# A change to a kernel

A Trainium2 kernel in raw Bass. Each change is traced through the code before it is run; then its result is given, and at the end why.

## The inputs

From the reference program:

~~~python
D_MODEL = 1024
BATCH = 1
SEQ = 512
DEPTH = 2
CHUNK = 64
EPS = 1e-6
D_RNN = 1536
RNN_BLOCKS = 16
BLOCK_W = D_RNN // RNN_BLOCKS
CONV_WIDTH = 4
LRU_C = 8.0
HEAD_DIM = 64
N_Q_HEADS = D_MODEL // HEAD_DIM
N_KV_HEADS = 2
GROUP = N_Q_HEADS // N_KV_HEADS
WINDOW = 128
WINDOW_CHUNKS = WINDOW // CHUNK
KEYS_PER_BLOCK = WINDOW_CHUNKS * CHUNK
NEG_INF = -1e30
D_FF = ((8 * D_MODEL // 3 + 255) // 256) * 256
kernel_name = "yoco_rglru_swa_sink_alibi_sandwich"
_drawn_inputs = setup_inputs
def setup_inputs(seed: int = 0) -> dict:
    key = jax.random.key(seed)
    ks = jax.random.split(key, 24)
    n_a = DEPTH // 2
    n_b = DEPTH - n_a
    f32 = jnp.float32
    nrm = lambda k, shape, fan: jax.random.normal(k, shape, f32) * fan ** -0.5
    gain = lambda k, shape: 1.0 + 0.05 * jax.random.normal(k, shape, f32)
    a0 = jax.random.uniform(ks[9], (n_a, D_RNN), f32, 0.9, 0.999)
    sig = a0 ** (1.0 / LRU_C)
    return {
        "x": jax.random.normal(ks[0], (BATCH, SEQ, D_MODEL), f32),
        "a_w_in": nrm(ks[1], (n_a, D_MODEL, 2 * D_RNN), D_MODEL),
        "a_conv_w": nrm(ks[2], (n_a, CONV_WIDTH, D_RNN), CONV_WIDTH),
        "a_conv_b": 0.01 * jax.random.normal(ks[3], (n_a, D_RNN), f32),
        "a_w_rg": nrm(ks[4], (n_a, RNN_BLOCKS, BLOCK_W, BLOCK_W), BLOCK_W),
        "a_b_rg": 0.01 * jax.random.normal(ks[5], (n_a, RNN_BLOCKS, BLOCK_W), f32),
        "a_w_ig": nrm(ks[6], (n_a, RNN_BLOCKS, BLOCK_W, BLOCK_W), BLOCK_W),
        "a_b_ig": 0.01 * jax.random.normal(ks[7], (n_a, RNN_BLOCKS, BLOCK_W), f32),
        "a_lam": jnp.log(sig / (1.0 - sig)),
        "a_w_out": nrm(ks[8], (n_a, D_RNN, D_MODEL), D_RNN),
        "kv_norm": gain(ks[10], (D_MODEL,)),
        "w_kv": nrm(ks[11], (D_MODEL, 2 * N_KV_HEADS * HEAD_DIM), D_MODEL),
        "b_w_q": nrm(ks[12], (n_b, D_MODEL, N_Q_HEADS * HEAD_DIM), D_MODEL),
        "b_sinks": jax.random.normal(ks[13], (n_b, N_Q_HEADS), f32),
        "b_w_o": nrm(ks[14], (n_b, N_Q_HEADS * HEAD_DIM, D_MODEL), N_Q_HEADS * HEAD_DIM),
        "ffn_w_gu": nrm(ks[15], (DEPTH, D_MODEL, 2 * D_FF), D_MODEL),
        "ffn_w_down": nrm(ks[16], (DEPTH, D_FF, D_MODEL), D_FF),
        "mix_pre": gain(ks[17], (DEPTH, D_MODEL)),
        "mix_post": gain(ks[18], (DEPTH, D_MODEL)),
        "ffn_pre": gain(ks[19], (DEPTH, D_MODEL)),
        "ffn_post": gain(ks[20], (DEPTH, D_MODEL)),
    }
def setup_inputs(seed=0):
    import zlib
    import numpy as np
    out = dict(_drawn_inputs(seed))
    spreads = {}
    factors = {'a_b_rg': 23.658, 'a_b_ig': 8.0}
    for name, (base, spread) in spreads.items():
        noise = np.random.default_rng([zlib.crc32(name.encode()), seed]).standard_normal(out[name].shape)
        drawn = base * np.exp(spread * noise) if base else spread * noise
        out[name] = __import__('jax').numpy.asarray(drawn.astype(out[name].dtype))
    for name, factor in factors.items():
        out[name] = (out[name] * factor).astype(out[name].dtype)
    return out
~~~

## The kernel

This version passes the check below. Parts that the changes do not touch are left out, as marked.

~~~python
import concourse.bass as bass
from concourse import mybir
from contextlib import ExitStack
F32 = mybir.dt.float32
F32R = mybir.dt.float32r
I32 = mybir.dt.int32
ALU = mybir.AluOpType
ACT = mybir.ActivationFunctionType
AX = mybir.AxisListType
P = 128
D, S, R, FF = 1024, 512, 1536, 2816
DC, RC, FC = D // P, R // P, FF // P
TC = S // P
BW = 96
HD, HEADS, CHUNK = 64, 16, 64
EPS = 1e-6
MASKED = 1e33
W_COLS = 1024
CREDIT = 8
T_IN = 0
T_OUT = T_IN + 32
T_GU = [T_OUT + 16, 0]
T_DN = [T_GU[0] + 44, 0]
T_KV = T_DN[0] + 32
T_Q = T_KV + 4
T_O = T_Q + 8
T_GU[1] = T_O + 8
T_DN[1] = T_GU[1] + 44
DN_K = [6, 5, 6, 5]
DN_AT = [0, 6, 11, 17]
RI_AT = [0, 256, 640 - 128]
RI_PAIRS = [[0, 1], [0, 1, 2], [1, 2]]
RI_COLS = 896
IN_RAW = [0, 1, 2, 3, None, None, 0, 1]
PREP = {"mix": 0, "ffn0": 1, "kv": 2, "q": 3, "ffn1": 4}
SQS = {"mix": 0, "ffn0": 1, "kv": 2, "ffn1": 3}
RES = {"ffn0": 0, "kv": 1, "ffn1": 2, "out": 3}
BLOCK_NORM = {"post_mix0": 0, "post_ffn0": 1, "post_mix1": 2, "post_ffn1": 3}
NORM = {"mix": 0, "post_mix0": 1, "ffn0": 2, "post_ffn0": 3, "kv": 4, "post_mix1": 5, "ffn1": 6, "post_ffn1": 7}
# ... lines 40 to 45 stand in the diff
    def inc(self, ins):
        ins.then_inc(self.sem, 1)
        self.n += 1
        return self.n + self.shift
def repeat(eng, times, count, per_turn, body):
    if times <= 0:
        return
    start = count.n
    with eng.Fori(0, times) as i:
        count.shift = i * per_turn
        body(i)
        assert count.n - start == per_turn, (count.n - start, per_turn)
    count.n, count.shift = start + times * per_turn, 0
def trunk(nc, x, a_w_in, a_conv_w, a_conv_b, a_w_rg, a_b_rg, a_w_ig, a_b_ig, a_lam, a_w_out,
# ... lines 60 to 62 left out
    def sb(name, shape, dt=F32, offset=None):
        n = 4
        for d in shape[1:]:
            n *= d
        if offset is None:
            offset = at["top"]
            at["top"] += (n + 31) // 32 * 32
        at[name] = offset
        return nc.alloc_sbuf_tensor_at(name, shape, dt, offset=offset)
# ... lines 72 to 89 left out
    dist = sb("dist", [P, 3 * CHUNK])
    slopes = sb("slopes", [P, HEADS])
    sinks_in = sb("sinks_in", [P, HEADS])
    sinks = sb("sinks", [P, DC, TC, 2])
    rstd = sb("rstd", [P, S])
# ... lines 95 to 101 left out
    xp = sb("xp", [P, S + 4])
    xc = sb("xc", [P, 3, S])
    xc_hi = sb("xc_hi", [P, 3, S], F32R)
    xc_lo = sb("xc_lo", [P, 3, S], F32R)
    gate = sb("gate", [P, 3, S])
    t_i = sb("t_i", [P, 3, S])
    t_u = sb("t_u", [P, 3, S])
    root = scratch[:, 0:3, :]
    decay = sb("decay", [P, S])
    state = scratch[:, 3, :]
    end_a = at["top"]
    at["top"] = U
    hid_hi = sb("hid_hi", [P, FC, S], F32R)
    hid_lo = sb("hid_lo", [P, FC, S], F32R)
    end_f = at["top"]
    at["top"] = U
    o_hi = sb("o_hi", [P, DC, S], F32R)
# ... lines 119 to 127 stand in the diff
    v_hi = sb("v_hi", [P, TC, P], F32R)
    v_lo = sb("v_lo", [P, TC, P], F32R)
    va_hi = sb("va_hi", [P, TC, P], F32R)
    va_lo = sb("va_lo", [P, TC, P], F32R)
    s_sb = sb("s_sb", [P, 2, TC, 2, 3 * CHUNK])
    p_hi = sb("p_hi", [P, 2, 4 * P], F32R)
    p_lo = sb("p_lo", [P, 2, 4 * P], F32R)
    sm = sb("sm", [P, 2, 6, 2 * TC])
    end_b = at["top"]
    o_tok = sb("o_tok", [P, DC, S], F32, U)
# ... lines 138 to 144 left out
    o_v = b_w_o[0].rearrange("(g c d) n -> g d c n", g=2, d=HD)
# ... lines 146 to 148 left out
    with ExitStack() as ctx:
        banks = [ctx.enter_context(nc.psum_tensor(f"bank{b}", [P, S], F32)) for b in range(6)]
        o_ps = ctx.enter_context(nc.psum_tensor("o_ps", [P, TC, 2, P], F32))
        stat = o_ps[:, 2:4, :, :].rearrange("p j g n -> p (j g n)")
        def sem(name):
            return ctx.enter_context(nc.semaphore(name))
        x_landed = [sem(f"x_landed{c}") for c in range(TC)]
# ... lines 156 to 168 left out
        tiles_done = sem("tiles_done")
# ... lines 170 to 197 left out
        hidlo_ready = sem("hidlo_ready")
        mix_free = sem("mix_free")
        sum_ready = sem("sum_ready")
        dve_steps = sem("dve_steps")
        kv_read = sem("kv_read")
        khi_ready = sem("khi_ready")
# ... lines 204 to 217 stand in the diff
        o_ready = sem("o_ready")
        ohi_ready = sem("ohi_ready")
        olo_ready = sem("olo_ready")
        ot_ready = sem("ot_ready")
        otok_ready = sem("otok_ready")
        block = ctx.enter_context(nc.Block())
        @block.sync
        def _(sp):
            uses = [0, 0, 0, 0]
            def load(t, slot, lag, src, cols, part=(0, P)):
                sp.lower_ap_dma(src)
                sp.wait_ge(w_lo_ready, CREDIT + t - lag + 1)
                dst = raw[part[0]:part[1], slot, 0:cols]
                return sp.dma_start(dst.rearrange("p (k n) -> p k n", n=P), src)
            for c in range(TC):
# ... lines 233 to 240 left out
            sp.dma_start(sinks_in[:, :], b_sinks[0:1, :].broadcast_to([P, HEADS])).then_inc(params_landed, 16)
            sp.wait_ge(zero_ready, 1)
            def group(g):
                t = T_IN + 8 * g
                lags = [2, 2, 6, 8 - 0, None, None, 6, 6]
                for p in range(8):
                    if IN_RAW[p] is None:
# ... lines 248 to 250 left out
                        sp.wait_ge(w_lo_ready, CREDIT + t + p - 8 + 1)
                        for (b, r0, n, k, p0), src in zip(ri_parts, blocks):
                            lo = RI_AT[k] + BW * b
                            sp.dma_start(ri_raw[p0:p0 + n, p - 4, lo:lo + BW], src).then_inc(ri_landed[p - 4], 16)
                    else:
                        half, m = (1, 3 * g + p) if p < 3 else (0, 3 * g + (0, 0, 0, 0, 0, 0, 1, 2)[p])
                        src = win_v[:, :, half, bass.ds(m, 1), :].rearrange("p k o c -> p k (o c)")
                        load(t + p, IN_RAW[p], lags[p], src, W_COLS).then_inc(raw_landed[IN_RAW[p]], 16)
            with sp.Fori(0, 4) as g:
                group(g)
            with sp.Fori(0, 4) as i:
                for s in range(4):
                    m, half = 2 * i + s // 2, s % 2
                    load(T_OUT + 4 * i + s, s, 2 if s < 2 else 4, wout_v[:, 6 * half:6 * half + 6, bass.ds(P * m, P)],
                         6 * P).then_inc(raw_landed[s], 16)
            def ffn(f):
                with sp.Fori(0, FC // 2) as i:
                    for s in range(4):
                        m, up = 2 * i + s // 2, s % 2
                        load(T_GU[f] + 4 * i + s, s, 4, gu_v[f][:, :, up, bass.ds(P * m, P)],
                             W_COLS).then_inc(raw_landed[s], 16)
# ... lines 272 to 278 left out
            with sp.Fori(0, 2) as i:
                for s in range(4):
# ... lines 281 to 283 left out
                    sp.wait_ge(w_lo_ready, CREDIT + T_Q + m - 4 + 1)
# ... lines 285 to 287 left out
            with sp.Fori(0, 2) as i:
                for s in range(4):
# ... lines 290 to 292 left out
                    sp.wait_ge(w_lo_ready, CREDIT + T_O + m - 4 + 1)
# ... lines 294 to 303 left out
        def _(pool):
            steps = Count(pool_steps)
            def then(ins):
                pool.wait_ge(pool_steps, steps.inc(ins))
# ... lines 308 to 319 left out
        def _(act):
            steps = Count(act_steps)
            landed = [0, 0, 0, 0]
            def split_hi(t, slot, raw_slot, count, cols):
                act.wait_ge(raw_landed[raw_slot], 16 * count)
                act.wait_ge(tiles_done, CREDIT + t - 4 + 1)
                nc.scalar.copy(w_hi[:, slot, 0:cols], raw[:, raw_slot, 0:cols]).then_inc(w_hi_ready, 1)
            def split_ri(t, g, slot, which):
                act.wait_ge(ri_landed[which], 96 * (g + 1))
                act.wait_ge(tiles_done, CREDIT + t - 4 + 1)
                nc.scalar.copy(w_hi[:, slot, 0:RI_COLS], ri_raw[:, which, :]).then_inc(w_hi_ready, 1)
            def prep(k, stage, gain_col, dst_hi, squares=True):
                nc.scalar.mul(dst_hi[:, k, :], h[:, k, :], gains[:, gain_col + k:gain_col + k + 1]).then_inc(xhi_ready, 1)
# ... lines 333 to 337 left out
            def root_of_mean(norm):
# ... lines 339 to 342 left out
                nc.scalar.activation(std, stat, ACT.Sqrt, bias=eps[:, 0:1], scale=1.0 / D).then_inc(std_ready, 1)
            act.sem_inc(ri_free, 3)
            act.sem_inc(mix_free, 2)
            act.wait_ge(lam_abs, 1)
            nc.scalar.activation(sp_t[:, 1, :], sp_t[:, 0, :], ACT.Exp, scale=-1.0).then_inc(lam_exp, 1)
            act.wait_ge(params_ready, 1)
            for k in range(DC):
                act.wait_ge(xt_ready, k + 1)
                nc.scalar.copy(h[:, k, :], banks[4 + k % 2][:, :]).then_inc(h_copied, 1)
                act.wait_ge(h_copied, k + 1)
                nc.scalar.mul(x_hi[:, k, :], h[:, k, :], gains[:, G_MIX_PRE + k:G_MIX_PRE + k + 1]).then_inc(xhi_ready, 1)
# ... lines 354 to 360 left out
            def group(g, last=False):
# ... lines 362 to 373 left out
                for p in range(3):
# ... lines 375 to 377 left out
                    nc.scalar.activation(xc[:, p, :], xp[:, 1:S + 1], ACT.Identity, bias=rnn[:, bass.ds(R_CONV_B + c, 1)],
                                         scale=rnn[:, bass.ds(R_CONV_W + c, 1)]).then_inc(tap_ready, 1)
                    act.wait_ge(conv_ready, c + 1)
                    nc.scalar.copy(xc_hi[:, p, :], xc[:, p, :]).then_inc(xchi_ready, 1)
# ... lines 382 to 387 left out
                act.wait_ge(tiles_done, CREDIT + t + 4 + 1)
                for j in range(3):
                    ins = nc.scalar.activation(t_u[:, j, :], banks[3 + j][:, :], ACT.Tanh,
                                               bias=half_b[:, bass.ds(3 * g + j, 1)], scale=0.5)
                    ins.then_inc(ri_free, 1)
                ahead(5)
                act.wait_ge(tiles_done, CREDIT + t + 5 + 1)
                for j in range(3):
                    nc.scalar.activation(t_i[:, j, :], banks[3 + j][:, :], ACT.Tanh,
                                         bias=half_b[:, bass.ds(RC + 3 * g + j, 1)], scale=0.5).then_inc(ri_free, 1)
# ... lines 398 to 418 left out
            def out_chunk(stage, m, par, gain_col, t):
                n = DC * OUTS[stage] + m
                act.wait_ge(tiles_done, CREDIT + t + 1)
# ... lines 422 to 437 left out
            base = [8 + 4, 8 + 4, 4 + 4, 4 + 4]
# ... lines 439 to 445 left out
            def ffn(f, base):
                residual(f"ffn{f}", f"post_mix{f}", G_FFN_PRE + DC * f, x_hi)
                root_of_mean(f"ffn{f}")
                def pairs(i, last=False):
                    for a in range(2):
                        n = FC * f + 2 * i + a
                        for s in (2 * a, 2 * a + 1):
                            slot = (s + 3) % 4
# ... lines 454 to 462 left out
                b2 = [n + FC // 2 for n in base]
                def down(m, par, last=False):
                    for s in range(4):
                        slot = (s + 3) % 4
                        cols = DN_K[slot] * P
                        if last and s > 0:
                            cols = 4 * P if f == 0 else 0
                        if cols:
                            split_hi(T_DN[f] + 4 * m + s + 3, slot, slot, b2[slot] + m + (2 if s > 0 else 1), cols)
                    out_chunk(f"ffn{f}", m, par, G_FFN_POST + DC * f, T_DN[f] + 4 * m + 3)
                def two(i, last=False):
                    down(2 * i, 0)
                    down(2 * i + 1, 1, last)
                repeat(act, DC // 2 - 1, steps, 0, two)
                two(DC // 2 - 1, last=True)
                return [n + DC for n in b2]
            base = ffn(0, base)
# ... lines 480 to 488 stand in the diff
            act.wait_ge(kv_read, 1)
            nc.scalar.copy(k_hi[:, :], kv[:, 0, :]).then_inc(khi_ready, 1)
            act.wait_ge(v_turned, 1)
# ... lines 492 to 555 stand in the diff
                act.wait_ge(ot_ready, k + 1)
                nc.scalar.copy(o_tok[:, k, :], banks[4 + k % 2][:, :]).then_inc(otok_ready, 1)
        @block.vector
        def _(dve):
            v = nc.vector
            steps = Count(dve_steps)
            def then(ins):
                dve.wait_ge(dve_steps, steps.inc(ins))
            def split_lo(t, slot, raw_slot, cols):
                dve.wait_ge(w_hi_ready, t + 1)
                v.tensor_tensor(w_lo[:, slot, 0:cols], raw[:, raw_slot, 0:cols], w_hi[:, slot, 0:cols].bitcast(F32),
                                ALU.subtract).then_inc(w_lo_ready, 1)
            def split_lo_ri(t, slot, which):
                dve.wait_ge(w_hi_ready, t + 1)
                v.tensor_tensor(w_lo[:, slot, 0:RI_COLS], ri_raw[:, which, :], w_hi[:, slot, 0:RI_COLS].bitcast(F32),
                                ALU.subtract).then_inc(w_lo_ready, 1)
            def input_lo(k, stage, gain_col, hi, lo):
                dve.wait_ge(xhi_ready, DC * PREP[stage] + k + 1)
                v.scalar_tensor_tensor(out=lo[:, k, :], in0=h[:, k, :], scalar=gains[:, gain_col + k:gain_col + k + 1],
                                       in1=hi[:, k, :].bitcast(F32), op0=ALU.mult, op1=ALU.subtract).then_inc(x_ready, 1)
            def reciprocal_of_root(norm):
                dve.wait_ge(std_ready, NORM[norm] + 1)
                v.reciprocal(rstd[:, :], std).then_inc(rstd_ready, 1)
                dve.wait_ge(rstd_ready, NORM[norm] + 1)
# ... lines 580 to 587 stand in the diff
            then(v.tensor_copy(rnn[:, :], banks[1][:, 0:R_ROWS]))
            lam = rnn[:, R_LAM:R_LAM + RC]
            v.tensor_scalar(half_b[:, :], rnn[:, R_BRG:R_BRG + 2 * RC], 0.5, None, ALU.mult)
            v.tensor_scalar(sp_t[:, 3, :], lam, -1.0, 0.0, ALU.mult, ALU.max)
            then(v.tensor_scalar(sp_t[:, 2, :], lam, -1.0, None, ALU.mult))
            v.tensor_tensor(sp_t[:, 0, :], sp_t[:, 2, :], lam, ALU.max).then_inc(lam_abs, 1)
            dve.wait_ge(lam_exp, 1)
            then(v.tensor_scalar(sp_t[:, 0, :], sp_t[:, 1, :], 2.0, None, ALU.add))
            then(v.reciprocal(sp_t[:, 0, :], sp_t[:, 0, :]))
            then(v.tensor_tensor(sp_t[:, 1, :], sp_t[:, 1, :], sp_t[:, 0, :], ALU.mult))
            then(v.tensor_tensor(sp_t[:, 2, :], sp_t[:, 1, :], sp_t[:, 1, :], ALU.mult))
            then(v.tensor_scalar(sp_t[:, 0, :], sp_t[:, 2, :], 1.0 / 15, 1.0 / 13, ALU.mult, ALU.add))
            for n in (11, 9, 7, 5, 3, 1):
                then(v.tensor_tensor(sp_t[:, 0, :], sp_t[:, 0, :], sp_t[:, 2, :], ALU.mult))
                then(v.tensor_scalar(sp_t[:, 0, :], sp_t[:, 0, :], 1.0 / n, None, ALU.add))
            then(v.tensor_tensor(sp_t[:, 0, :], sp_t[:, 0, :], sp_t[:, 1, :], ALU.mult))
            then(v.tensor_scalar(sp_t[:, 0, :], sp_t[:, 0, :], 2.0, None, ALU.mult))
            then(v.tensor_tensor(sp_t[:, 0, :], sp_t[:, 0, :], sp_t[:, 3, :], ALU.add))
# ... lines 606 to 614 left out
            v.memset(dist[CHUNK:P, 0:CHUNK], MASKED).then_inc(params_ready, 1)
# ... lines 616 to 622 left out
            def group(g, last=False):
# ... lines 624 to 636 left out
                for j in range(3):
                    c = 3 * g + j
                    dve.wait_ge(tiles_done, CREDIT + t + j + 1)
                    v.tensor_tensor(xp[:, 4:S + 4], banks[j][:, :], rstd[:, :], ALU.mult).then_inc(xp_ready, 1)
                    ahead(j)
                    dve.wait_ge(tap_ready, c + 1)
                    for k in range(1, 4):
                        ins = v.scalar_tensor_tensor(out=xc[:, j, :], in0=xp[:, 1 + k:S + 1 + k],
# ... lines 645 to 651 left out
                def gate_in(j):
                    dve.wait_ge(tiles_done, CREDIT + t + (3, 6, 7)[j] + 1)
                    v.tensor_tensor(gate[:, j, :], banks[j][:, :], rstd[:, :], ALU.mult).then_inc(gate_ready, 1)
                def recurrence(j):
# ... lines 656 to 665 left out
                    v.tensor_tensor(gate[:, j, :], state, gate[:, j, :], ALU.mult).then_inc(y_ready, 1)
                def y_low(j):
                    c = 3 * g + j
                    dve.wait_ge(yhi_ready, c + 1)
                    v.tensor_tensor(y_lo[:, bass.ds(c, 1), :].rearrange("p o n -> p (o n)"), gate[:, j, :],
                                    y_hi[:, bass.ds(c, 1), :].rearrange("p o n -> p (o n)").bitcast(F32),
                                    ALU.subtract).then_inc(ylo_ready, 1)
# ... lines 673 to 689 left out
            def sum_squares(stage, m):
                n = DC * OUTS[stage] + m
                dve.wait_ge(mix_free, 2 + n + 1)
                v.tensor_tensor(sq_sum, sq_sum, sq[:, 0, :], ALU.add).then_inc(sum_ready, 1)
# ... lines 694 to 703 left out
            def residual(stage, norm, gain_col=None, hi=None, lo=None):
                reciprocal_of_root(norm)
                for k in range(DC):
                    then(v.tensor_tensor(mix[:, k, :], mix[:, k, :], rstd[:, :], ALU.mult))
                    v.tensor_tensor(h[:, k, :], h[:, k, :], mix[:, k, :], ALU.add).then_inc(h_ready, 1)
# ... lines 709 to 712 left out
            def ffn(f):
                residual(f"ffn{f}", f"post_mix{f}", G_FFN_PRE + DC * f, x_hi, x_lo)
                reciprocal_of_root(f"ffn{f}")
                def pairs(i, last=False):
                    for a in range(2):
                        n = FC * f + 2 * i + a
                        for s in (2 * a, 2 * a + 1):
                            slot = (s + 3) % 4
                            split_lo(T_GU[f] + 4 * i + s + 3, slot, slot, DN_K[slot] * P if last and s > 0 else W_COLS)
                        dve.wait_ge(tiles_done, CREDIT + T_GU[f] + 4 * i + 2 * a + 1 + 1)
                        v.tensor_tensor(scratch[:, a, :], banks[2 * a][:, :], rstd[:, :], ALU.mult).then_inc(g_ready, 1)
# ... lines 724 to 731 left out
                        v.tensor_tensor(hid_lo[:, at_m, :].rearrange("p o n -> p (o n)"), scratch[:, 2 + a, :],
                                        hid_hi[:, at_m, :].rearrange("p o n -> p (o n)").bitcast(F32),
                                        ALU.subtract).then_inc(hidlo_ready, 1)
                repeat(dve, FC // 2 - 1, steps, 0, pairs)
# ... lines 736 to 738 left out
                def down(m, last=False):
                    for s in range(4):
                        slot = (s + 3) % 4
                        cols = DN_K[slot] * P
                        if last and s > 0:
                            cols = 4 * P if f == 0 else 0
                        if cols:
                            split_lo(T_DN[f] + 4 * m + s + 3, slot, slot, cols)
                    sum_squares(f"ffn{f}", m)
                repeat(dve, DC - 1, steps, 0, down)
                down(DC - 1, last=True)
            ffn(0)
# ... lines 751 to 758 stand in the diff
            v.tensor_tensor(kv[:, 1, :], banks[1][:, :], rstd[:, :], ALU.mult)
            v.tensor_tensor(kv[:, 0, :], banks[0][:, :], rstd[:, :], ALU.mult).then_inc(kv_read, 1)
            dve.wait_ge(khi_ready, 1)
            v.tensor_tensor(k_lo[:, :], kv[:, 0, :], k_hi[:, :].bitcast(F32), ALU.subtract)
            dve.wait_ge(vhi_ready, 2)
            v.tensor_tensor(v_lo[:, :, :], banks[3][:, :].rearrange("p (j n) -> p j n", n=P), v_hi[:, :, :].bitcast(F32),
                            ALU.subtract)
            v.tensor_tensor(va_lo[0:HD, 1:TC, :], banks[2][0:HD, P:S].rearrange("p (j n) -> p j n", n=P),
# ... lines 767 to 851 stand in the diff
        def _(pe):
            def products(ps, hi_w, lo_w, hi_x, lo_x, first, final):
                nc.tensor.matmul(ps, hi_w, hi_x, start=first, stop=False)
                nc.tensor.matmul(ps, hi_w, lo_x, start=False, stop=False)
                return nc.tensor.matmul(ps, lo_w, hi_x, start=False, stop=final)
            def tile(ps, slot, at, k, first, final, hi=x_hi, lo=x_lo):
                cols = slice(at * P, at * P + P)
                return products(ps, w_hi[:, slot, cols], w_lo[:, slot, cols], hi[:, k, :], lo[:, k, :], first, final)
            def tile_ready(t):
                pe.wait_ge(w_lo_ready, CREDIT + t + 1)
# ... lines 862 to 865 left out
            pe.sem_inc(tiles_done, CREDIT)
# ... lines 867 to 879 left out
            def block_gates(g):
                for which in range(2):
# ... lines 882 to 885 left out
                    for m in range(3):
                        pe.wait_ge(ri_free, 6 * g + 3 * which + m + 1)
                        ks = RI_PAIRS[m]
# ... lines 889 to 893 left out
                    ins.then_inc(tiles_done, 1)
            def t_slot(p):
                return p % 4
            def xg_tile(g, p, n, bank):
# ... lines 898 to 904 left out
                ins.then_inc(tiles_done, 1)
# ... lines 906 to 912 left out
            for k in range(DC):
# ... lines 914 to 916 left out
                for p in range(3):
# ... lines 918 to 920 left out
                    if k == DC - 1:
                        ins.then_inc(tiles_done, 1)
# ... lines 923 to 930 left out
            def w_out(i, first=False):
                for s in range(4):
# ... lines 933 to 941 left out
                    ins.then_inc(tiles_done, 1)
# ... lines 943 to 948 left out
            def ffn(f):
                sum_block(f"post_mix{f}", f"mix{f}")
                def pair(n, a, first=False):
# ... lines 952 to 954 left out
                    for k in range(DC):
                        if first:
                            pe.wait_ge(x_ready, DC * PREP[f"ffn{f}"] + k + 1)
                        for u in range(2):
                            ins = tile(banks[2 * a + u][:, :], 2 * a + u, k, k, k == 0, k == DC - 1)
                            if k == DC - 1:
                                ins.then_inc(tiles_done, 1)
# ... lines 962 to 968 left out
                def down(m, par, first=False):
                    pe.wait_ge(mix_free, DC * OUTS[f"ffn{f}"] + m + 1)
                    for s in range(4):
# ... lines 972 to 977 left out
                        ins.then_inc(tiles_done, 1)
# ... lines 979 to 985 left out
            for k in range(DC):
                pe.wait_ge(x_ready, DC * PREP["kv"] + k + 1)
                for u in range(2):
                    s = 2 * (k // 4) + u
                    if k % 4 == 0:
                        tile_ready(T_KV + s)
                    ins = tile(banks[u][:, :], s, k % 4, k, k == 0, k == DC - 1, xkv_hi, xkv_lo)
                    if k % 4 == 3:
                        ins.then_inc(tiles_done, 1)
                sum_chunk("kv", k)
            pe.wait_ge(kv_read, 1)
            for j in range(TC):
                ins = nc.tensor.transpose(banks[3][:, j * P:(j + 1) * P], kv[:, 1, j * P:(j + 1) * P], ident[:, :])
# ... lines 999 to 1036 stand in the diff
                    for g in range(2):
# ... lines 1038 to 1074 stand in the diff
                for k in range(DC):
                    ins = tile(banks[4 + s % 2][:, :], s, k, k, k == 0, k == DC - 1, o_hi, o_lo)
                ins.then_inc(tiles_done, 1)
            with pe.Fori(0, 2) as i:
                for s in range(4):
                    w_o(4 * i + s, s)
            ffn(1)
            sum_block("post_ffn1", "ffn1")
            for k in range(DC):
# ... lines 1084 to 1086 left out
                for c in range(TC):
# ... lines 1088 to 1106 left out
~~~

## The check

Each version is built for the chip and then run in the instruction-level simulator with its race detector on. The run must end, and the outputs must be finite and agree with the reference within bounds. A version can fail by a data race, a semaphore race, a deadlock, NaN or inf, wrong values, a read of memory that it has not written, or a refusal by the build. The simulator fills memory that was never written with NaN and refuses most reads of bytes that still belong to an earlier tile.

## Change 1, to the kernel above

~~~diff
--- before.py
+++ after.py
@@ -40,6 +40,13 @@
 OUTS = {"mix0": 0, "ffn0": 1, "mix1": 2, "ffn1": 3}
 G_MIX_PRE, G_MIX_POST, G_FFN_PRE, G_FFN_POST, G_KV, G_ROWS = 0, 16, 32, 48, 64, 72
 R_CONV_W, R_CONV_B, R_BRG, R_BIG, R_LAM, R_ROWS = 0, 48, 60, 72, 84, 96
+PAIRS_H = HEADS // 2
+STEPS = range(-1, PAIRS_H + 1)
+Q_BANK = [4, 1] + [5] * 6
+Q_PARTS = [range(0), range(0, 3), range(3, 6), range(6, 8)]
+def o_half(m, j):
+    pair, half = (m - 2, 1) if j == 0 else (m - 1, 0) if j == 2 else (-1, 0)
+    return (pair, half) if 0 <= pair < PAIRS_H else None
 class Count:
     def __init__(self, sem):
         self.sem, self.n, self.shift = sem, 0, 0
@@ -119,9 +126,9 @@
     o_lo = sb("o_lo", [P, DC, S], F32R)
     xkv_hi = sb("xkv_hi", [P, DC, S], F32R, at["o_hi"])
     xkv_lo = sb("xkv_lo", [P, DC, S], F32R, at["o_lo"])
-    q = sb("q", [P, DC, S])
-    q_hi = sb("q_hi", [P, S], F32R)
-    q_lo = sb("q_lo", [P, S], F32R)
+    q = sb("q", [P, 2, S])
+    q_hi = sb("q_hi", [P, 2, S], F32R)
+    q_lo = sb("q_lo", [P, 2, S], F32R)
     kv = sb("kv", [P, 2, S])
     k_hi = sb("k_hi", [P, S], F32R)
     k_lo = sb("k_lo", [P, S], F32R)
@@ -204,14 +211,16 @@
         v_turned = sem("v_turned")
         vhi_ready = sem("vhi_ready")
         v_ready = sem("v_ready")
-        q_free = sem("q_free")
+        q_read = sem("q_read")
         qhi_ready = sem("qhi_ready")
         qlo_ready = sem("qlo_ready")
         s_ready = sem("s_ready")
-        s_free = sem("s_free")
+        s_read = sem("s_read")
         max_ready = sem("max_ready")
         p_exp = sem("p_exp")
-        p_ready = sem("p_ready")
+        den_ready = sem("den_ready")
+        p0_ready = sem("p0_ready")
+        p1_ready = sem("p1_ready")
         pt_ready = sem("pt_ready")
         phi_ready = sem("phi_ready")
         plo_ready = sem("plo_ready")
@@ -480,9 +489,9 @@
             split_hi(T_KV + 3, 3, 3, base[3] + 1, 4 * P)
             residual("kv", "post_ffn0", G_KV, xkv_hi)
             root_of_mean("kv")
-            for s in range(2):
-                split_hi(T_Q + s, s, s, base[s] + 3, W_COLS)
             base = [n + 1 for n in base]
+            for s in range(3):
+                split_hi(T_Q + s, s, s, base[s] + 2, W_COLS)
             for k in range(DC):
                 nc.scalar.mul(x_hi[:, k, :], h[:, k, :], gains[:, G_MIX_PRE + DC + k:G_MIX_PRE + DC + k + 1])\
                     .then_inc(xhi_ready, 1)
@@ -492,64 +501,69 @@
             nc.scalar.copy(v_hi[:, :, :], banks[3][:, :].rearrange("p (j n) -> p j n", n=P)).then_inc(vhi_ready, 1)
             nc.scalar.copy(va_hi[0:HD, 1:TC, :], banks[2][0:HD, P:S].rearrange("p (j n) -> p j n", n=P))\
                 .then_inc(vhi_ready, 1)
-            def q_tiles(i, last=False):
-                for s in range(4):
-                    slot = (s + 2) % 4
-                    t = T_Q + 4 * i + s + 2
-                    split_hi(t, slot, slot, base[slot] + 2 * i + (4 if s >= 2 else 2), W_COLS)
-            repeat(act, 1, steps, 0, q_tiles)
-            q_tiles(1, last=True)
-            base = [n + 4 for n in base]
-            def softmax(m, b):
-                act.wait_ge(max_ready, m + 1)
-                for j in range(TC):
+            def q_high(m):
+                act.wait_ge(q_read, m + 1)
+                nc.scalar.copy(q_hi[:, m % 2, :], q[:, m % 2, :]).then_inc(qhi_ready, 1)
+            def exponentials(m, js):
+                if js[0] == 0:
+                    act.wait_ge(max_ready, m + 1)
+                for j in js:
                     c0 = CHUNK if j == 0 else 0
                     for g in range(2):
-                        nc.scalar.activation(s_sb[:, b, j, g, c0:], s_sb[:, b, j, g, c0:], ACT.Exp,
-                                             bias=sm[:, b, 1, 2 * j + g:2 * j + g + 1],
-                                             accum_out=sm[:, b, 3, 2 * j + g:2 * j + g + 1])
-                nc.scalar.activation(sm[:, b, 4, :], sm[:, b, 2, :], ACT.Exp).then_inc(p_exp, 1)
-            def q_high(m):
-                if not isinstance(m, int) or m > 0:
-                    act.wait_ge(s_ready, TC * m)
-                nc.scalar.copy(q_hi[:, :], q[:, bass.ds(m, 1), :].rearrange("p o n -> p (o n)")).then_inc(qhi_ready, 1)
-            def turned(m, b):
+                        n = 2 * j + g
+                        nc.scalar.activation(s_sb[:, m % 2, j, g, c0:], s_sb[:, m % 2, j, g, c0:], ACT.Exp,
+                                             bias=sm[:, m % 2, 1, n:n + 1], accum_out=sm[:, m % 2, 3, n:n + 1])
+                if js[-1] == TC - 1:
+                    nc.scalar.activation(sm[:, m % 2, 4, :], sm[:, m % 2, 2, :], ACT.Exp).then_inc(p_exp, 1)
+            def p_high(n):
+                act.wait_ge(pt_ready, n + 1)
+                if n % TC > 0:
+                    nc.scalar.copy(p_hi[0:HD, n % 2, 2 * P:], banks[2 + n % 2][0:HD, 2 * P:])
+                nc.scalar.copy(p_hi[:, n % 2, 0:2 * P], banks[2 + n % 2][:, 0:2 * P]).then_inc(phi_ready, 1)
+            def o_high(m, half):
+                act.wait_ge(o_ready, 2 * m + half + 1)
+                js = slice(2 * half, 2 * half + 2)
+                for g in range(2):
+                    rows = slice(HD * g, HD * g + HD)
+                    ins = nc.scalar.copy(o_hi[rows, m, :].rearrange("p (j n) -> p j n", n=P)[:, js, :],
+                                         o_ps[rows, js, g, :])
+                ins.then_inc(ohi_ready, 1)
+            q_high(0)
+            q_high(1)
+            for m in STEPS:
                 for j in range(TC):
-                    n = TC * m + j
-                    act.wait_ge(pt_ready, n + 1)
-                    if j > 0:
-                        nc.scalar.copy(p_hi[0:HD, j % 2, 2 * P:], banks[4 + j % 2][0:HD, 2 * P:])
-                    nc.scalar.copy(p_hi[:, j % 2, 0:2 * P], banks[4 + j % 2][:, 0:2 * P]).then_inc(phi_ready, 1)
-                act.wait_ge(o_ready, m + 1)
-                for g in range(2):
-                    ins = nc.scalar.copy(
-                        o_hi[HD * g:HD * g + HD, bass.ds(m, 1), :].rearrange("p o (j n) -> p (o j) n", n=P),
-                        o_ps[HD * g:HD * g + HD, :, g, :])
-                ins.then_inc(ohi_ready, 1)
-            act.wait_ge(q_free, 2 + DC)
-            q_high(0)
-            def heads(i, last=False):
-                for b in range(2):
-                    m = 2 * i + b
-                    softmax(m, b)
-                    if not (last and b == 1):
-                        q_high(m + 1)
-                    turned(m, b)
-            repeat(act, DC // 2 - 1, steps, 0, heads)
-            heads(DC // 2 - 1, last=True)
+                    if j == 0 and 2 <= m + 2 < PAIRS_H:
+                        q_high(m + 2)
+                    if 0 <= TC * m + j - 3 < TC * PAIRS_H:
+                        p_high(TC * m + j - 3)
+                    if j < 2 and 0 <= m < PAIRS_H:
+                        exponentials(m, range(2 * j, 2 * j + 2))
+                    if j == 1 and m + 4 < PAIRS_H + 3:
+                        t = m + 4
+                        split_hi(T_Q + t, t % 4, t % 4, base[t % 4] + 2 * (t // 4 + 1), W_COLS)
+                    if j == 2 and 0 <= m < PAIRS_H:
+                        act.wait_ge(den_ready, m + 1)
+                        for n in range(TC):
+                            c0 = CHUNK if n == 0 else 0
+                            ins = nc.scalar.mul(s_sb[:, m % 2, n, 1, c0:], s_sb[:, m % 2, n, 1, c0:],
+                                                sm[:, m % 2, 5, 2 * n + 1:2 * n + 2])
+                        ins.then_inc(p1_ready, 1)
+                    if o_half(m, j):
+                        o_high(*o_half(m, j))
+            o_high(PAIRS_H - 1, 1)
+            base = [n + 4 for n in base]
             def w_o(i, last=False):
                 for s in range(4):
-                    slot = (s + 2) % 4
-                    t = T_O + 4 * i + s + 2
-                    if last and s >= 2:
+                    slot = (s + 3) % 4
+                    t = T_O + 4 * i + s + 3
+                    if last and s >= 1:
                         split_hi(t, slot, slot, base[slot] + 4 + 1, W_COLS)
                     else:
-                        split_hi(t, slot, slot, base[slot] + 2 * i + (4 if s >= 2 else 2), W_COLS)
+                        split_hi(t, slot, slot, base[slot] + 2 * i + (4 if s >= 1 else 2), W_COLS)
                     out_chunk("mix1", 4 * i + s, s % 2, G_MIX_POST + DC, T_O + 4 * i + s)
             repeat(act, 1, steps, 0, w_o)
             w_o(1, last=True)
             base = [n + 4 for n in base]
-            split_hi(T_GU[1] + 2, 2, 2, base[2] + 1, W_COLS)
             base = ffn(1, base)
             residual("out", "post_ffn1", None)
             for k in range(DC):
@@ -580,8 +594,6 @@
             dve.sem_inc(w_lo_ready, CREDIT)
             dve.sem_inc(gate_ready, 3)
             dve.sem_inc(gu_free, 2)
-            dve.sem_inc(q_free, 2)
-            dve.sem_inc(s_free, 2)
             dve.sem_inc(sum_ready, 1)
             dve.wait_ge(rows_ready, 2)
             v.tensor_copy(gains[:, :], banks[0][:, 0:G_ROWS])
@@ -751,8 +763,8 @@
             split_lo(T_KV + 3, 3, 3, 4 * P)
             residual("kv", "post_ffn0", G_KV, xkv_hi, xkv_lo)
             reciprocal_of_root("kv")
-            split_lo(T_Q, 0, 0, W_COLS)
-            split_lo(T_Q + 1, 1, 1, W_COLS)
+            for s in range(3):
+                split_lo(T_Q + s, s, s, W_COLS)
             for k in range(DC):
                 input_lo(k, "q", G_MIX_PRE + DC, x_hi, x_lo)
             dve.wait_ge(tiles_done, CREDIT + T_KV + 3 + 1)
@@ -767,85 +779,92 @@
                             va_hi[0:HD, 1:TC, :].bitcast(F32), ALU.subtract).then_inc(v_ready, 1)
             for b in range(2):
                 then(v.memset(s_sb[:, b, 0, :, 0:CHUNK], -1e30))
-            def q_tiles(i, last=False):
-                for s in range(4):
-                    slot = (s + 2) % 4
-                    split_lo(T_Q + 4 * i + s + 2, slot, slot, W_COLS)
-                    m = 4 * i + s
-                    dve.wait_ge(tiles_done, CREDIT + T_Q + m + 1)
-                    v.scalar_tensor_tensor(out=q[:, bass.ds(m, 1), :].rearrange("p o n -> p (o n)"),
-                                           in0=banks[s % 2][:, :], scalar=HD ** -0.5, in1=rstd[:, :], op0=ALU.mult,
-                                           op1=ALU.mult).then_inc(q_free, 1)
-            repeat(dve, 1, steps, 0, q_tiles)
-            q_tiles(1, last=True)
+            def q_in(m):
+                dve.wait_ge(tiles_done, CREDIT + T_Q + m + 1)
+                v.scalar_tensor_tensor(out=q[:, m % 2, :], in0=banks[Q_BANK[m]][:, :], scalar=HD ** -0.5, in1=rstd[:, :],
+                                       op0=ALU.mult, op1=ALU.mult).then_inc(q_read, 1)
             def q_low(m):
                 dve.wait_ge(qhi_ready, m + 1)
-                v.tensor_tensor(q_lo[:, :], q[:, bass.ds(m, 1), :].rearrange("p o n -> p (o n)"),
-                                q_hi[:, :].bitcast(F32), ALU.subtract).then_inc(qlo_ready, 1)
-            def row_max(m, b):
-                for j in range(TC):
-                    n = TC * m + j
-                    dve.wait_ge(s_ready, n + 1)
-                    c0 = CHUNK if j == 0 else 0
-                    for g in range(2):
-                        ins = v.scalar_tensor_tensor(out=s_sb[:, b, j, g, c0:], in0=dist[:, c0:],
-                                                     scalar=slopes[:, bass.ds(m + DC * g, 1)],
-                                                     in1=banks[2 * g + j % 2][:, c0:3 * CHUNK], op0=ALU.mult, op1=ALU.add)
-                    ins.then_inc(s_free, 1)
-                dve.wait_ge(s_free, 2 + TC * (m + 1))
+                v.tensor_tensor(q_lo[:, m % 2, :], q[:, m % 2, :], q_hi[:, m % 2, :].bitcast(F32), ALU.subtract)\
+                    .then_inc(qlo_ready, 1)
+            def biased(m, j):
+                dve.wait_ge(s_ready, TC * m + j + 1)
+                c0 = CHUNK if j == 0 else 0
+                for g in range(2):
+                    head = m + PAIRS_H * g
+                    ins = v.scalar_tensor_tensor(out=s_sb[:, m % 2, j, g, c0:], in0=dist[:, c0:],
+                                                 scalar=slopes[:, head:head + 1], in1=banks[g][:, c0:3 * CHUNK],
+                                                 op0=ALU.mult, op1=ALU.add)
+                ins.then_inc(s_read, 1)
+            def row_max(m):
+                b = m % 2
+                dve.wait_ge(s_read, TC * (m + 1))
                 then(v.tensor_reduce(sm[:, b, 0, :], s_sb[:, b, :, :, :].rearrange("p j g w -> p (j g) w"), AX.X, ALU.max))
-                sink = sinks[:, bass.ds(m, 1), :, :].rearrange("p o j g -> p (o j g)")
+                sink = sinks[:, m, :, :].rearrange("p j g -> p (j g)")
                 then(v.tensor_tensor(sm[:, b, 0, :], sm[:, b, 0, :], sink, ALU.max))
                 v.tensor_scalar(sm[:, b, 1, :], sm[:, b, 0, :], -1.0, None, ALU.mult)
                 v.tensor_tensor(sm[:, b, 2, :], sink, sm[:, b, 0, :], ALU.subtract).then_inc(max_ready, 1)
-                dve.wait_ge(max_ready, m + 1)
-            def normalise(m, b):
+            def normalise(m):
+                b = m % 2
                 dve.wait_ge(p_exp, m + 1)
                 then(v.tensor_tensor(sm[:, b, 5, :], sm[:, b, 3, :], sm[:, b, 4, :], ALU.add))
-                then(v.reciprocal(sm[:, b, 5, :], sm[:, b, 5, :]))
+                v.reciprocal(sm[:, b, 5, :], sm[:, b, 5, :]).then_inc(den_ready, 1)
+                dve.wait_ge(den_ready, m + 1)
+                for n in range(TC):
+                    c0 = CHUNK if n == 0 else 0
+                    ins = v.tensor_scalar(s_sb[:, b, n, 0, c0:], s_sb[:, b, n, 0, c0:], sm[:, b, 5, 2 * n:2 * n + 1],
+                                          None, ALU.mult)
+                ins.then_inc(p0_ready, 1)
+            def p_low(n):
+                dve.wait_ge(phi_ready, n + 1)
+                bank = banks[2 + n % 2]
+                if n % TC > 0:
+                    v.tensor_tensor(p_lo[0:HD, n % 2, 2 * P:], bank[0:HD, 2 * P:], p_hi[0:HD, n % 2, 2 * P:].bitcast(F32),
+                                    ALU.subtract)
+                v.tensor_tensor(p_lo[:, n % 2, 0:2 * P], bank[:, 0:2 * P], p_hi[:, n % 2, 0:2 * P].bitcast(F32),
+                                ALU.subtract).then_inc(plo_ready, 1)
+            def o_low(m, half):
+                dve.wait_ge(ohi_ready, 2 * m + half + 1)
+                js = slice(2 * half, 2 * half + 2)
+                for g in range(2):
+                    rows = slice(HD * g, HD * g + HD)
+                    lo = o_lo[rows, m, :].rearrange("p (j n) -> p j n", n=P)[:, js, :]
+                    hi = o_hi[rows, m, :].rearrange("p (j n) -> p j n", n=P)[:, js, :]
+                    ins = v.tensor_tensor(lo, o_ps[rows, js, g, :], hi.bitcast(F32), ALU.subtract)
+                ins.then_inc(olo_ready, 1)
+            q_in(0)
+            q_in(1)
+            q_low(0)
+            q_low(1)
+            for m in STEPS:
                 for j in range(TC):
-                    c0 = CHUNK if j == 0 else 0
-                    for g in range(2):
-                        ins = v.tensor_scalar(s_sb[:, b, j, g, c0:], s_sb[:, b, j, g, c0:],
-                                              sm[:, b, 5, 2 * j + g:2 * j + g + 1], None, ALU.mult)
-                ins.then_inc(p_ready, 1)
-            def turned(m, b):
-                for j in range(TC):
-                    dve.wait_ge(phi_ready, TC * m + j + 1)
-                    if j > 0:
-                        v.tensor_tensor(p_lo[0:HD, j % 2, 2 * P:], banks[4 + j % 2][0:HD, 2 * P:],
-                                        p_hi[0:HD, j % 2, 2 * P:].bitcast(F32), ALU.subtract)
-                    v.tensor_tensor(p_lo[:, j % 2, 0:2 * P], banks[4 + j % 2][:, 0:2 * P],
-                                    p_hi[:, j % 2, 0:2 * P].bitcast(F32), ALU.subtract).then_inc(plo_ready, 1)
-                dve.wait_ge(ohi_ready, m + 1)
-                for g in range(2):
-                    lo = o_lo[HD * g:HD * g + HD, bass.ds(m, 1), :].rearrange("p o (j n) -> p (o j) n", n=P)
-                    hi = o_hi[HD * g:HD * g + HD, bass.ds(m, 1), :].rearrange("p o (j n) -> p (o j) n", n=P)
-                    ins = v.tensor_tensor(lo, o_ps[HD * g:HD * g + HD, :, g, :], hi.bitcast(F32), ALU.subtract)
-                ins.then_inc(olo_ready, 1)
-            q_low(0)
-            row_max(0, 0)
-            q_low(1)
-            def heads_ahead(i, last=False):
-                for b in range(2):
-                    m = 2 * i + b
-                    normalise(m, b)
-                    if not (last and b == 1):
-                        row_max(m + 1, 1 - b)
-                    turned(m, b)
-                    if not last:
-                        q_low(m + 2)
-            repeat(dve, DC // 2 - 1, steps, 8, heads_ahead)
-            heads_ahead(DC // 2 - 1, last=True)
+                    if j == 0:
+                        if 2 <= m + 2 < PAIRS_H:
+                            q_in(m + 2)
+                        if 0 <= m < PAIRS_H:
+                            row_max(m)
+                    if j == 1:
+                        if 2 <= m + 2 < PAIRS_H:
+                            q_low(m + 2)
+                        if m + 4 < PAIRS_H + 3:
+                            split_lo(T_Q + m + 4, m % 4, m % 4, W_COLS)
+                    if j == 2 and 0 <= m < PAIRS_H:
+                        normalise(m)
+                    if m + 1 < PAIRS_H:
+                        biased(m + 1, j)
+                    if 0 <= TC * m + j - 3 < TC * PAIRS_H:
+                        p_low(TC * m + j - 3)
+                    if o_half(m, j):
+                        o_low(*o_half(m, j))
+            o_low(PAIRS_H - 1, 1)
             clear_sum()
             def w_o(i, last=False):
                 for s in range(4):
-                    slot = (s + 2) % 4
-                    split_lo(T_O + 4 * i + s + 2, slot, slot, W_COLS)
+                    slot = (s + 3) % 4
+                    split_lo(T_O + 4 * i + s + 3, slot, slot, W_COLS)
                     sum_squares("mix1", 4 * i + s)
             repeat(dve, 1, steps, 0, w_o)
             w_o(1, last=True)
-            split_lo(T_GU[1] + 2, 2, 2, W_COLS)
             ffn(1)
             residual("out", "post_ffn1")
         @block.tensor
@@ -999,38 +1018,40 @@
             for j in range(1, TC):
                 ins = nc.tensor.transpose(banks[2][0:HD, j * P:(j + 1) * P], kv[:, 1, j * P - HD:j * P], ident[:, :])
             ins.then_inc(v_turned, 1)
-            def q_chunk(m, s, first=False):
-                tile_ready(T_Q + m)
-                pe.wait_ge(q_free, m + 1)
-                for k in range(DC):
-                    if first:
+            def q_chunk(m, ks):
+                if ks[0] == 0:
+                    tile_ready(T_Q + m)
+                    if m >= 3:
+                        pe.wait_ge(q_read, m)
+                for k in ks:
+                    if m == 0:
                         pe.wait_ge(x_ready, DC * PREP["q"] + k + 1)
-                    ins = tile(banks[s % 2][:, :], s, k, k, k == 0, k == DC - 1)
-                ins.then_inc(tiles_done, 1)
-            for s in range(4):
-                q_chunk(s, s, first=(s == 0))
-            with pe.Fori(0, 1) as i:
-                for s in range(4):
-                    q_chunk(4 * i + 4 + s, s)
-            pe.wait_ge(v_ready, 1)
-            pe.wait_ge(q_free, 2 + DC)
-            def scores(m):
-                pe.wait_ge(qlo_ready, m + 1)
-                for j in range(TC):
-                    pe.wait_ge(s_free, TC * m + j + 1)
-                    c0 = CHUNK if j == 0 else 0
-                    keys = slice(j * P - CHUNK + c0, j * P + P)
-                    for g in range(2):
-                        rows = slice(HD * g, HD * g + HD)
-                        qs = slice(j * P, (j + 1) * P)
-                        ins = products(banks[2 * g + j % 2][:, c0:3 * CHUNK], q_hi[rows, qs], q_lo[rows, qs],
-                                       k_hi[rows, keys], k_lo[rows, keys], True, True)
-                    ins.then_inc(s_ready, 1)
-            def turn(m, b, j):
-                n = TC * m + j
-                if not isinstance(n, int) or n >= 2:
+                    ins = tile(banks[Q_BANK[m]][:, :], m % 4, k, k, k == 0, k == DC - 1)
+                if ks[-1] == DC - 1:
+                    ins.then_inc(tiles_done, 1)
+            def scores(m, j):
+                if j == 0:
+                    pe.wait_ge(qlo_ready, m + 1)
+                if m > 0 or j > 0:
+                    pe.wait_ge(s_read, TC * m + j)
+                else:
+                    pe.wait_ge(q_read, 2)
+                c0 = CHUNK if j == 0 else 0
+                keys = slice(j * P - CHUNK + c0, j * P + P)
+                for g in range(2):
+                    rows = slice(HD * g, HD * g + HD)
+                    qs = slice(j * P, (j + 1) * P)
+                    ins = products(banks[g][:, c0:3 * CHUNK], q_hi[rows, m % 2, qs], q_lo[rows, m % 2, qs],
+                                   k_hi[rows, keys], k_lo[rows, keys], True, True)
+                ins.then_inc(s_ready, 1)
+            def turn(n):
+                m, j, b = n // TC, n % TC, n // TC % 2
+                if j == 0:
+                    pe.wait_ge(p0_ready, m + 1)
+                    pe.wait_ge(p1_ready, m + 1)
+                if n >= 2:
                     pe.wait_ge(plo_ready, n - 1)
-                bank = banks[4 + j % 2]
+                bank = banks[2 + n % 2]
                 for g in range(2):
                     ins = nc.tensor.transpose(bank[:, g * P:(g + 1) * P], s_sb[:, b, j, g, CHUNK:3 * CHUNK], ident[:, :])
                 if j > 0:
@@ -1038,37 +1059,35 @@
                         ins = nc.tensor.transpose(bank[0:HD, (2 + g) * P:(3 + g) * P], s_sb[:, b, j, g, 0:CHUNK],
                                                   ident[:, :])
                 ins.then_inc(pt_ready, 1)
-            def values(m, j):
-                pe.wait_ge(plo_ready, TC * m + j + 1)
+            def values(n):
+                m, j = n // TC, n % TC
+                pe.wait_ge(plo_ready, n + 1)
+                if m > 0 and j % 2 == 0:
+                    pe.wait_ge(olo_ready, 2 * m - 1 + j // 2)
                 o = o_ps[:, j, :, :].rearrange("p g n -> p (g n)")
-                both = slice(0, 2 * P)
-                ins = products(o, v_hi[:, j, :], v_lo[:, j, :], p_hi[:, j % 2, both], p_lo[:, j % 2, both], True, j == 0)
+                both, before = slice(0, 2 * P), slice(2 * P, 4 * P)
+                ins = products(o, v_hi[:, j, :], v_lo[:, j, :], p_hi[:, n % 2, both], p_lo[:, n % 2, both], True, j == 0)
                 if j > 0:
-                    before = slice(2 * P, 4 * P)
-                    ins = products(o, va_hi[0:HD, j, :], va_lo[0:HD, j, :], p_hi[0:HD, j % 2, before],
-                                   p_lo[0:HD, j % 2, before], False, True)
-                return ins
-            scores(0)
-            def heads(i, last=False):
-                for b in range(2):
-                    m = 2 * i + b
-                    if not (last and b == 1):
-                        scores(m + 1)
-                    pe.wait_ge(p_ready, m + 1)
-                    turn(m, b, 0)
-                    turn(m, b, 1)
-                    if not isinstance(m, int) or m > 0:
-                        pe.wait_ge(olo_ready, m)
-                    for j in range(TC):
-                        ins = values(m, j)
-                        if j + 2 < TC:
-                            turn(m, b, j + 2)
+                    ins = products(o, va_hi[0:HD, j, :], va_lo[0:HD, j, :], p_hi[0:HD, n % 2, before],
+                                   p_lo[0:HD, n % 2, before], False, True)
+                if j % 2:
                     ins.then_inc(o_ready, 1)
-            heads(0)
-            with pe.Fori(0, DC // 2 - 2) as i:
-                heads(i + 1)
-            heads(DC // 2 - 1, last=True)
-            pe.wait_ge(olo_ready, DC)
+            pe.wait_ge(kv_read, 1)
+            q_chunk(0, range(DC))
+            q_chunk(1, range(DC))
+            q_chunk(2, range(DC))
+            pe.wait_ge(v_ready, 1)
+            for m in STEPS:
+                for j in range(TC):
+                    if m + 1 < PAIRS_H:
+                        scores(m + 1, j)
+                    if 3 <= m + 3 < PAIRS_H and Q_PARTS[j]:
+                        q_chunk(m + 3, Q_PARTS[j])
+                    if 0 <= TC * m + j - 3 < TC * PAIRS_H:
+                        turn(TC * m + j - 3)
+                    if 0 <= TC * m + j - 4 < TC * PAIRS_H:
+                        values(TC * m + j - 4)
+            pe.wait_ge(olo_ready, 2 * PAIRS_H)
             def w_o(m, s):
                 tile_ready(T_O + m)
                 pe.wait_ge(mix_free, DC * OUTS["mix1"] + m + 1)
~~~

### Trace

1. Hunks in order.
 - Constants: `PAIRS_H`=8, `STEPS`=-1..8, `Q_BANK`=[4,1,5,5,5,5,5,5], `Q_PARTS`, `o_half`.
 - Buffers: `q` shrinks from 8 to 2 slots; `q_hi`/`q_lo` grow from 1 to 2.
 - Semaphores: `q_free`, `s_free`, `p_ready` go; `q_read`, `s_read`, `den_ready`, `p0_ready`, `p1_ready` come.
 - Scalar: Q tiles split 3 ahead, a per-step attention loop, part of the normalising, `w_o` lag 3, no `split_hi(T_GU[1] + 2, ...)`.
 - Vector: two initial `sem_inc` removed, same re-lagging, new step loop.
 - Tensor: Q chunks mixed into the step loop; scores in banks 0/1, turned p in banks 2/3, q in 4/1/5, values in `o_ps`.

2. Space. `q` loses 6*2048 = 12288 bytes; `q_hi` and `q_lo` gain 2048 each. The region shrinks by 8192 bytes. `o_tok` at U covers 16384 bytes, which is `o_hi` alone, as before. Closed.

3. Weight tiles. T_KV=T_Q-4, T_O=T_Q+8. Scalar order: T_KV+3, then T_Q+0,1,2, then the step loop at j==1 with t=m+4, for m=-1..6: T_Q+3..T_Q+10. T_Q+8, +9, +10 are T_O+0, 1, 2. `w_o` then makes T_O+3..T_O+10, that is through T_GU[1]+2. The ffn pairs begin at `T_GU[f] + 4 * i + s + 3`. No gap and no duplicate. Vector: 3, then m+4 for the same m, then `T_O + 4 * i + s + 3`. Same sequence.
 Slot of T_Q+m+4 is t%4 on the scalar side and m%4 on the vector side; for m=-1 both give 3.

4. Raw counts. The old code, with `base` after its `n + 1`, gave T_Q+2 (slot 2, s=0, i=0) base+2 and T_Q+4 (slot 0, s=2) base+4. Old T_Q+0 used base+3 before the increment, i.e. new base+2. New T_Q+0..2 use base+2, T_Q+3 has 2*(0+1)=2, T_Q+4..7 has 4, and T_O+0..2 has 2*3=6. Old T_O+0 (q_tiles i=1, s=2) was 2+4=6. Agreement. After `base + 4`, the new `w_o` at i=0, s=0 gives slot 3, T_O+3: base+2, old total 6; s=1, slot 0, T_O+4: base+4, old total 8. Last: s=0, T_O+7, base+4; s>=1, T_GU[1]+0..2: base+5. Old T_GU[1]+0 had base+4+1, and old T_GU[1]+2 had base+1 after a further +4, the same 5. Closed.

5. Could the loader and the splits stall one another? The loader waits `CREDIT + T_Q + m - 4 + 1`, a lag of four tiles, and produces T_Q+3 after T_KV+3 is low-split. The split of t waits `tiles_done >= CREDIT+t-3`: T_Q+3 needs T_KV+3 done; T_Q+4 needs T_Q+0 done; at step m the split of T_Q+m+4 needs chunk m finished. Chunk m is finished in PE step m-3. No stall. T_O+3 in `w_o` (i=0, s=0) needs T_Q+7, finished.
 PE chunk m+3 at step m needs low tile T_Q+m+3, which the vector makes at step m-1, j=1. The vector there waits for scalar step m-1. Earlier step, fine.

6. Initial waits. PE: `pe.wait_ge(kv_read, 1)` precedes q_chunk(0) to bank 4 and q_chunk(1) to bank 1. The vector reads banks 1 then 0, and only the second increments `kv_read`; in-order completion on the vector queue covers the first (the Trainium skill's PSUM page calls that queue strict FIFO). q_chunk(2) writes bank 5. Who last used banks 4 and 5? The kv phase does not use them (its `sum_chunk` writes `stat` in `o_ps`); ffn down output banks by parity were consumed by `out_chunk`, whose results feed `residual`. Closed for the visible lines.

7. q reuse. q_in(0) waits tile T_Q+0, reads bank 4, writes slot 0; q_in(1) bank 1, slot 1. `q_in(2)` at vector step 0, j=0 overwrites slot 0, read by scalar `q_high(0)` and vector `q_low(0)`. q_low(0) waited qhi_ready>=1, so the scalar read is ordered; the read in q_low(0) itself is ordered by biased(0,3)'s wait s_ready>=4, since scores(0,0) waited qlo_ready>=1. Scalar q_high(2) at step 0, j=0 overwrites `q_hi` slot 0, read by scores(0,*) and q_low(0). It waits only `q_read >= 3`. q_in(2) follows, on vector, biased(0,3) at step -1, j=3, which waited s_ready>=4, so all scores(0) were complete. That vector wait orders q_read's third increment after scores(0). q_low(2) at step 0, j=1 likewise. General m+2: biased(m,3) at vector step m-1 precedes. Closed.

8. Bank 5 for q. q_chunk(3) at PE step 0 waits `q_read >= 3`, the read of chunk 2. q_in(2) at vector step 0, j=0 needs T_Q+2, done. q_chunk(4) at PE step 1 waits 4: q_in(3) at vector step 1, j=0. Is that before any vector wait on PE step 1? Vector step 0, j=3 biased(1,3) needs scores(1,3), issued in PE step 0. Fine.

9. Score banks. scores(0,0) waits q_read>=2 so bank 1 is free, and bank 0 by kv_read. scores(m,j) waits s_read>=4m+j, the previous reader of both banks. PE step m, j=0: scores(m+1,0) waits 4(m+1), biased(m,3) from vector step m-1. Closed. The count 4m+j is met only by ordered vector increments.

10. Turned p. At linear position L=4m+j: turn(L-3), values(L-4). turn(0) is at step 0, j=3, and needs p0, p1 of 0. Vector normalise(0) at step 0, j=2 needs p_exp>=1, from scalar step 0, j=1; scalar multiplies at j=2 after den_ready. Before that the vector does biased(1,0), biased(1,1), whose scores PE issues at step 0, j=0,1. Scalar at step 0, j=0 does q_high(2) and exponentials, then at j=1 split_hi T_Q+4, needing chunk 0. No cycle. At step 1: scalar j=0 does p_high(1): pt_ready 2 requires turn(1) at PE step 1, j=0, preceded by scores(2,0), needing qlo 3 (vector step 0, j=1). q_chunk(4) part is empty at j=0. Then turn(1), values(0) needs plo_ready 1: p_low(0) at vector step 0, j=3, after scalar p_high(0) at step 0, j=3. Good. Vector step 1, j=0: q_in(3) needs chunk 3 (PE step 0, j=3), then row_max(1), biased(2,0), p_low(1). Good.
 turn(n) for n>=2 waits plo n-1, the reader of bank n%2 two earlier; p_low(n-2) sits one position earlier. Its order against scalar p_high follows phi_ready. Closed. turn(0) into bank 2 and turn(1) into 3: v_ready covers the v reads.

11. p_hi reuse: p_high(n) overwrites slot n%2, read by values(n-2). Does pt_ready n+1 imply values(n-2) done? At position L PE issues turn(L-3), then values(L-4). So values(n-2) is issued at position n+2 and turn(n) at n+3. Matmuls complete in program order, and a transpose is a matmul; pt_ready attaches to it. p_low waits phi_ready. Closed.

12. s_sb reuse. biased(m+2,j) overwrites slot m%2 from vector step m+1, j=0, while turn reads it. turn(4m+j) occurs at position 4m+j+3: turn(4m) at step m, j=3; turn(4m+1) at step m+1, j=0; turn(4m+2) at j=1; turn(4m+3) at j=2. biased(m+2,0) at vector step m+1, j=0 writes s_sb[:,b,0], read by turn(4m). It waits s_ready of scores(m+2,0), issued at PE step m+1, j=0, after turn(4m). biased(m+2,1) waits scores(m+2,1) at j=1, after turn(4m+1). Same for 2 and 3. Ordered by PE completion. The scalar's multiplies precede p1_ready, waited by turn(4m). Closed.

13. Statistics `sm`. row_max(m+2) at step m+2 rewrites slots 0..2, of which 1 and 2 are read by exponentials(m), finished by p_exp m+1, waited in normalise(m). Slot 5, rewritten by normalise(m+2), is read by scalar multiplies of m; the vector waits p_exp for m+2, later on scalar. Scalar's `accum_out` slot 3 for m+2 waits max_ready m+3, after normalise(m). Masked block 0 columns 0:64 are only memset -1e30; c0 keeps them unmultiplied and turn reads CHUNK on for j=0. Does the vector tensor_scalar race the scalar multiply? g=0 against g=1: disjoint.
 exponentials waits max_ready, set after biased reads; row_max waited s_read. `max_ready` self-wait removed: normalise reads only columns 3, 4, written by scalar. Fine.

14. o_ps. values(4m+j) accumulates in o_ps[:,j], 256 fp32 = 1 KiB; two j share a 2 KiB bank. values(j=0) waits olo_ready>=2m-1, half 0 of m-1; j=2 waits 2m. o_ready increments on odd j, after both in a bank. start=True for j=1 clears bits of the bank but not data; j=0's group has already finished. o_high(m,half) reads after o_ready 2m+half+1, and o_low follows it.
 Timing: values(4m+1) at position 4m+5: step m+1, j=1; o_half(m+1,2) = (m,0). values(4m+3) at step m+1, j=3; o_half(m+2,0) = (m,1). values(4(m+1)) is at step m+2, j=0, waiting olo 2m+1, given at step m+1, j=2. values(4(m+1)+2) at step m+2, j=2 needs olo 2m+2 from step m+2, j=0. Vector there at j=0 does p_low(4(m+2)-3), needing PE turn at j=0, issued before that wait. No cycle. o_half(8,0)=(6,1), (8,2)=(7,0), then final (7,1). values(31) at position 35 = step 8, j=3. Covered.

15. o_ps against `stat`: banks 2:4 were read by Sqrt for the kv norm; values start after v_ready, later than rstd. `o_hi` aliases `xkv_hi`; o_high(0,0) follows kv chunks. Residual reads of xkv finished by PE order. p_hi's first writes: values(0) with `before` is skipped for j=0; j>0 rows 0:HD are written. p_high's scalar and p_low's vector reads of one bank are ordered by phi_ready.
 One more: p_low (vector, bank 2/3) and turn of the other parity use different banks. Biased in bank 0/1 against scores of the next j in the same bank is held by s_read.

16. x_hi rewriting for "q" relies on unchanged lines. clear_sum is on vector after the last o_low; `w_o` uses banks 4/5 after olo 16. Bank 5's last reader, q_in(7), precedes. `rstd` is read by q_in(7) at step 5, and rewritten after `w_o`. The vector's same-engine q_in→q_low waits through qhi. k_lo's readiness for scores comes through v_ready.

17. Forecast: no fault appears. The riskiest access is `q_high(m+2)` overwriting `q_hi` while scores(m) may read it; `dve.wait_ge(s_ready, TC * m + j + 1)` ahead of q_in closes it. The unseen residue is in omitted lines only. A pass is expected.

Verdict before the run: it passes the check (chance of passing: 83 in 100).

### Result

The version passed the check.

## Why change 1 passed

A near version deadlocked:

~~~text
DeadlockException: Deadlock detected!
simulate(): machine quiescent with 14 timeline(s) still parked — deadlock:
  The program has branches, so an instruction said to be still to come may never run.
  Core 0: PE is stuck at I-5707 (RegisterMove, just after kernel.py:873): olo_ready (Sem174) is 15 and must be >= 16. Everything found on this core that adds to it has run; DVE I-3213 (TensorTensor, kernel.py:832) is the last in program order.
  Core 0: ACT is stuck at I-1698 (Activation, kernel.py:431): tiles_done (Sem12
~~~

From that version to this one:

~~~diff
--- before.py
+++ after.py
@@ -551,4 +551,5 @@
                     if o_half(m, j):
                         o_high(*o_half(m, j))
+            o_high(PAIRS_H - 1, 1)
             base = [n + 4 for n in base]
             def w_o(i, last=False):
@@ -856,4 +857,5 @@
                     if o_half(m, j):
                         o_low(*o_half(m, j))
+            o_low(PAIRS_H - 1, 1)
             clear_sum()
             def w_o(i, last=False):
~~~

The near version breaks at the tail of the software pipeline. `o_half` yields a half only for j 0 and 2. Over `STEPS` (-1 to 8), j==0 gives half 1 of pairs 0 to 6, seven entries, and j==2 gives half 0 of pairs 0 to 7, eight. The loop therefore covers 15 of 16 halves; half 1 of pair 7 would need step 9, which does not exist. `pe.wait_ge(olo_ready, 2 * PAIRS_H)` asks for 16. A `wait_ge` is met only if the increments issued on its semaphore reach its value; here the vector stream issues them.

`o_high(PAIRS_H - 1, 1)` and `o_low(PAIRS_H - 1, 1)` after the loops supply the last half. `o_low` waits `ohi_ready` 16, which that `o_high` gives; `o_high` waits `o_ready` 16, which `values(31)` gives at step 8, j=3.

The near version lacks both lines. Its message shows `olo_ready` at 15 with 16 required, every adder found already run, and DVE I-3213 the last. ACT is likely parked in `out_chunk` on a `w_o` tile that PE never reaches; the message is cut off there. Removing only one of the two lines was not run. The omission also leaves that half of `o_hi` and `o_lo` unwritten, but PE stops before reading it.

The trace in hindsight. The forecast was right. Step 14 decided it: its list ends "(8,2)=(7,0), then final (7,1)", and step 16 ties `w_o` to "olo 16". Neither wrote out the count 7 + 8 + 1, which is what the near version gets wrong.

Step 10 is false where it says "p_low(n-2) sits one position earlier". `turn(n)` stands at position n+3 and `p_low(n-2)` at n+1, two positions earlier; the conclusion holds.

Three smaller statements are also false, without harm to the conclusions. Step 15 says "banks 2:4" for `stat`: the slice `o_ps[:, 2:4, :, :]` takes j 2 and 3, 512 fp32 or one 2 KiB bank of `o_ps`, and not `banks[2]` and `banks[3]`. Step 5 puts chunk m in PE step m-3, which holds only from chunk 3 on; chunks 0 to 2 run before the step loop. Step 13 says that `normalise` reads only columns 3 and 4 of `sm`; it also reads column 5, which it writes itself and orders with `then` and `den_ready`.

Step 6 rested on left-out lines for earlier uses of banks 4 and 5, and it drew completion order from a page that says only that the vector queue is strict FIFO. Step 16 placed `clear_sum` by its printed call; the body of `clear_sum` is left out. The pass shows the checker found no fault there; it does not settle the chip.

To carry over. When a loop is turned into a skewed pipeline, count the trips of each guarded stage over the whole step range, add the calls before and after the loop, and compare the total with the final wait on that stage's semaphore.
